# A change to a kernel

A Trainium2 kernel in raw Bass. Each change is traced through the code before it is run; then its result is given, and at the end why.

## The inputs

From the reference program:

~~~python
D_MODEL = 2048
BATCH = 1
SEQ = 256
DEPTH = 1
HEAD_DIM = 64
NSA_WIDTH = D_MODEL // 2
NSA_HEADS = NSA_WIDTH // HEAD_DIM
NSA_KV_HEADS = NSA_HEADS // 4
NSA_KV_WIDTH = NSA_KV_HEADS * HEAD_DIM
CMP_BLOCK = 32
CMP_STRIDE = 16
CMP_HIDDEN = 4 * HEAD_DIM
SEL_BLOCK = 64
SEL_TOPK = 16
WINDOW = 512
Q_BLOCK = 128
SEL_FORCE = 1.0e4
MLSTM_WIDTH = D_MODEL // 4
MLSTM_HEADS = 4
MLSTM_HEAD_DIM = MLSTM_WIDTH // MLSTM_HEADS
MLSTM_CHUNK = 64
MLSTM_CONV = 4
CONV_CHANNELS = D_MODEL // 4
CONV_WIDTH = 31
MIX_WIDTH = NSA_WIDTH + MLSTM_WIDTH + CONV_CHANNELS
IN_SPLITS = (NSA_WIDTH, NSA_KV_WIDTH, NSA_KV_WIDTH, NSA_KV_WIDTH, NSA_KV_WIDTH, NSA_KV_WIDTH, NSA_KV_WIDTH, 3 * NSA_HEADS, MLSTM_WIDTH, MLSTM_WIDTH, MLSTM_WIDTH, MLSTM_WIDTH, MLSTM_HEADS, MLSTM_HEADS, 2 * CONV_CHANNELS)
IN_WIDTH = sum(IN_SPLITS)
N_GROUPS = 4
EXPERTS_PER_GROUP = 8
N_EXPERTS = N_GROUPS * EXPERTS_PER_GROUP
EXPERT_HIDDEN = D_MODEL // 4
TOP_K_INNER = 2
MOE_BLOCK = 128
NORM_EPS = 1e-6
~~~

The reference program's inputs, by name, type and shape:

~~~text
x: float32 [1, 256, 2048]
attn_norm_g: float32 [1, 2048]
w_in: float32 [1, 2048, 5688]
cmp_pos_k: float32 [1, 32, 64]
cmp_w1_k: float32 [1, 2048, 256]
cmp_w2_k: float32 [1, 256, 64]
cmp_pos_v: float32 [1, 32, 64]
cmp_w1_v: float32 [1, 2048, 256]
cmp_w2_v: float32 [1, 256, 64]
nsa_out_g: float32 [1, 1024]
mlstm_conv_w: float32 [1, 4, 1024]
mlstm_conv_b: float32 [1, 1024]
mlstm_i_bias: float32 [1, 4]
mlstm_f_bias: float32 [1, 4]
mlstm_out_g: float32 [1, 512]
conv_w: float32 [1, 31, 512]
conv_b: float32 [1, 512]
conv_ln_g: float32 [1, 512]
conv_ln_b: float32 [1, 512]
w_out: float32 [1, 2048, 2048]
ffn_norm_g: float32 [1, 2048]
router_w_group: float32 [1, 2048, 4]
router_b_group: float32 [1, 4]
router_w_expert: float32 [1, 2048, 32]
router_b_expert: float32 [1, 4, 8]
expert_w_gate: float32 [1, 32, 2048, 512]
expert_w_up: float32 [1, 32, 2048, 512]
expert_w_down: float32 [1, 32, 512, 2048]
final_norm_g: float32 [2048]
~~~

## The kernel

This version passes the check below. Parts that the changes do not touch are left out, as marked.

~~~python
from contextlib import ExitStack
import concourse.bass as bass
import numpy as np
from concourse import mybir
F32 = mybir.dt.float32
I32 = mybir.dt.int32
ALU = mybir.AluOpType
ACT = mybir.ActivationFunctionType
AX = mybir.AxisListType.X
P = 128
T = 256
TT = T // P
D = 2048
# ... lines 14 to 23 left out
SLOTS = 64
RING = 6
CHUNKS = 6
BLOCKS = 9
KINDS = {"fixed": [64, 64], "twin": [64, 64], "pair": [64, 64], "mixed": [64, 32, 32], "small": [32] * 4}
GROUP_ORDER = ["fixed", "small", "mixed", "twin", "mixed", "mixed", "mixed", "mixed", "mixed", "mixed", "small"]
QUADS = [KINDS[kind] for kind in GROUP_ORDER]
STATIC = 2
STEP = [(q, i) for q, quad in enumerate(QUADS) for i in range(len(quad))]
NV = len(STEP)
FIRST = [STEP.index((q, 0)) for q in range(len(QUADS))]
GATHER_LATE = [GROUP_ORDER[q] in ("fixed", "twin") for q in range(len(QUADS))]
TWIN_BANK = 3
TWIN = FIRST[GROUP_ORDER.index("twin")]
WIDTH_AT = [width for quad in QUADS for width in quad]
LOAD = [v - (v > TWIN) for v in range(NV)]
def ranks():
    wide, small = 1, 1 + sum(w == 64 for q in range(1, len(QUADS)) if GROUP_ORDER[q] != "twin" for w in QUADS[q])
    for s in range(NV):
        if s < STATIC:
            yield E - STATIC + s
        elif s in (TWIN, TWIN + 1):
            yield 0
        elif WIDTH_AT[s] == 64:
# ... lines 48 to 53 left out
def column_of(s):
    q, i = STEP[s]
    return sum(QUADS[q][:i])
def place_of(s):
    return STEP[s][0] % 2, column_of(s)
def scatters_at(s):
    q, i = STEP[s]
    twin = STEP[TWIN][0]
    if q in (0, twin):
        return []
    if q == twin + 1:
# ... lines 65 to 82 stand in the diff
    return max([m for m in range(n) if ADDS[m][3] == cols], default=-1) + 1
PAR_DMAS = 14
ROUTER_DMAS = 11
OV_PE, OV_ACT, OV_DVE = 16, 13, 5
OV_BANK = [4, 2, 4, 2]
OV_BUF = 1
# ... lines 89 to 91 left out
SMALL = WIDTH["gate"] + WIDTH["mi"] + WIDTH["mf"]
SLABS = ["cg0", "cg1", "ca0", "ca1", "mq0", "mq1", "mk0", "mk1", "small", "kc0", "vc0", "ks0", "kw0",
         "w1k", "w1v", "vs0", "q0", "q1", "q2", "q3", "vw0", "mv0", "mv1", "mo0", "mo1"]
def projection_units():
    units = []
    for n, name in enumerate(SLABS):
        part, s = (name, 0) if name in ("small", "w1k", "w1v") else (name[:-1], int(name[-1]))
        if part in ("small", "mv", "mo", "vs", "vw"):
            units += [(n, part, "rows", s, t) for t in range(TT)]
        elif part in ("w1k", "w1v"):
            if part == "w1v":
                units.append((n, part, "hidden", 0, 0))
        elif part == "q":
# ... lines 105 to 157 left out
def build(nc, x, attn_norm_g, w_in, cmp_pos_k, cmp_w1_k, cmp_w2_k, cmp_pos_v, cmp_w1_v, cmp_w2_v, nsa_out_g,
# ... lines 159 to 161 left out
    with ExitStack() as ctx:
# ... lines 163 to 166 left out
        PS = ctx.enter_context(nc.psum_tensor("PS", [P, 8, 512], F32))
# ... lines 168 to 170 left out
        ident = sb("ident", [P, P])
        ones = sb("ones", [P, P])
        upto = sb("upto", [P, P])
        before = sb("before", [P, P])
# ... lines 175 to 187 left out
        mix = mb("mix", [P, DK, T])
# ... lines 189 to 192 left out
        hT = mb("hT", [P, DK, T])
        nsa_q = mb("nsa_q", [P, 8, T])
# ... lines 195 to 229 left out
        Y2 = sb("Y2", [P, 2, D])
# ... lines 231 to 233 left out
        selw = sb("selw", [P, TT, P])
        SW = sb("SW", [P, 2, T])
# ... lines 236 to 239 left out
        ro = sb("ro", [P, 12, TT, E])
# ... lines 241 to 244 left out
        rank_p = sb("rank_p", [P, TT, NV])
        wgt_p = sb("wgt_p", [P, TT, NV])
        rw_t = sb("rw_t", [E, 2 * TT, P])
        perm = sb("perm", [E, NV])
        sort_k = sb("sort_k", [E, 3, NV])
        order_i = sb("order_i", [1, NV], I32)
# ... lines 251 to 253 left out
        rank_at = sb("rank_at", [E, NV])
        width_at = sb("width_at", [E, NV])
        twin_off = sb("twin_off", [P, NV])
        ovt = sb("ovt", [E, 7])
        own = sb("own", [E, 3, BLOCKS])
        blk_f = sb("blk_f", [P, 3 * BLOCKS])
        blk_i = sb("blk_i", [1, 3 * BLOCKS + 1], I32)
        blk_n = sb("blk_n", [1, 1])
        slot_1 = sb("slot_1", [P, SLOTS])
        spare_halves = [spare[:, 0:2048], spare[:, 2048:4096]]
        aside_halves = [fin_g[:, :], XG[:, 1, :, :].rearrange("p k n -> p (k n)")]
# ... lines 265 to 270 stand in the diff
        w2_loaded = sem("w2_loaded")
        bias_loaded = sem("bias_loaded")
        router_loaded = sem("router_loaded")
        gain_loaded = sem("gain_loaded")
        fing_loaded = sem("fing_loaded")
        w_loaded = [sem(f"w_loaded{s}") for s in range(RING)]
# ... lines 277 to 374 left out
        selw_ready = sem("selw_ready")
# ... lines 376 to 378 left out
        w_used = [sem(f"w_used{c}") for c in range(CHUNKS)]
        h_saved = sem("h_saved")
        h_turned_e = sem("h_turned_e")
        silu_done = sem("silu_done")
        hid_ready = sem("hid_ready")
        y_saved_a = sem("y_saved_a")
        y_saved_d = sem("y_saved_d")
        sw_filled = sem("sw_filled")
        sw_saved = sem("sw_saved")
        sc_filled = sem("sc_filled")
        sc_added = sem("sc_added")
# ... lines 390 to 442 left out
        def _(sp):
# ... lines 444 to 461 left out
            def load_chunk(e, n, c):
                g = CHUNKS * n + c
                if n and held_by(g) is not None:
                    m, d = divmod(held_by(g), CHUNKS)
                    sp.wait_ge(w_used[d], m + 1)
# ... lines 467 to 469 left out
            for m, pair in enumerate(OUT_SLOTS):
# ... lines 471 to 478 left out
                for half, s in enumerate(pair):
                    cols = slice(512 * m + 256 * half, 512 * m + 256 * half + 256)
                    for p in range(2):
                        for g in range(2):
                            sp.dma_start(ring[64 * g:64 * g + 64, s, 4 * p:4 * p + 4, :],
                                         wo_heads[p, g, :, :, cols]).then_inc(w_loaded[pair[0]], 16)
                    sp.dma_start(ring[:, s, 8:16, :], wo_rest[:, :, cols]).then_inc(w_loaded[pair[0]], 16)
# ... lines 486 to 500 left out
            sp.wait_ge(w_used[2], 2)
# ... lines 502 to 504 left out
            with sp.If(wanted > 0):
                with sp.Fori(0, BLOCKS) as b:
                    with sp.If(wanted > b):
                        e = sp.value_load(blk_i[0:1, bass.ds(b, 1)], min_val=0, max_val=E - 1)
                        for c in range(CHUNKS):
                            sp.wait_ge(w_used[c], E)
# ... lines 511 to 518 left out
            for t in range(TT):
                for cols in range(2):
                    sp.wait_ge(fin_ready[2 * t + cols], 1)
                    sp.dma_start(out[0, t * P:(t + 1) * P, 1024 * cols:1024 * (cols + 1)],
                                 x1[:, t, 1024 * cols:1024 * (cols + 1)]).then_inc(stored, 16)
            sp.wait_ge(stored, 16 * 2 * TT)
        @block.gpsimd
        def _(pool):
# ... lines 527 to 602 left out
            for h in range(2):
                pool.tensor_tensor(fold4[:, 32 * h:32 * h + 32], ident[:, 64 * h:64 * h + 32],
                                   ident[:, 64 * h + 32:64 * h + 64], ALU.add).then_inc(slots_ready, 1)
        @block.tensor
        def _(pe):
            def keep_warm(bank, times, n=14):
                for _ in range(times):
                    pe.matmul(PS[:, bank, 0:n * (EG + E)], ones[:, :],
                              roww[:, 0:n, :].rearrange("p k n -> p (k n)"), start=True, stop=True)
# ... lines 612 to 628 left out
            pe.matmul(PS[:, 1, 0:T], ones[:, :], diag[:, 0, 0:T], start=True, stop=True).then_inc(rstd_spread, 1)
# ... lines 630 to 722 left out
            def project(u):
# ... lines 724 to 735 left out
                for k in range(DK):
                    if u == 0:
                        pe.wait_ge(hT_ready, k + 1)
                    if kind == "rows":
                        cols = SMALL if part == "small" else 256
# ... lines 741 to 777 left out
            def scores(s, steps):
                p, t = STEPS[s]
                for i in range(HPG):
                    for c0, c1 in ((0, 272), (272, 528))[:t + 1]:
                        if pairs[0]:
                            pe.wait_ge(biased, 2 * pairs[0])
                        for g in range(2):
                            rows = slice(64 * g, 64 * g + 64)
# ... lines 786 to 909 left out
            keep_warm(4, 5)
            pe.wait_ge(picks_ready, 1)
            A = ro[:, 0, :, :]
# ... lines 913 to 920 left out
            def sort_turn():
                pe.wait_ge(wgt_ready, 1)
                for j, table in enumerate((rank, wgt)):
                    for t in range(TT):
                        mm = pe.transpose(PS[0:E, 5, (2 * j + t) * P:(2 * j + t + 1) * P], table[:, t, :], ident[:, :])
                mm.then_inc(sort_turned, 1)
            def sort_spreads():
                pe.wait_ge(sort_ready, 1)
                for j in range(2 * TT):
                    pe.matmul(PS[:, 4, 64 * j:64 * j + NV], rw_t[:, j, :], perm[:, :], start=True, stop=True)
                pe.matmul(PS[0:1, 4, 256:256 + NV], row_id[:, :], perm[:, :], start=True, stop=True)\
# ... lines 932 to 949 left out
            def gate_up(c, part=0, column=0, width=SLOTS, slot=None, bank=0):
                w = [half.rearrange("p (j n) -> p j n", j=4)
                     for half in halves_of(CHUNK_SLOT[c] if slot is None else slot)]
                for j in range(4):
                    for u in range(2):
                        mm = pe.matmul(PS[64 * u:64 * u + width, bank, :], XG[:, part, 4 * c + j, column:column + width],
                                       w[u][:, j, :], start=(c == 0 and j == 0), stop=(c == 3 and j == 3))
                return mm
            def gate_up_small(c, part, column, slot):
                w = [half.rearrange("p (j n) -> p j n", j=4) for half in halves_of(slot)]
# ... lines 960 to 967 left out
            def hidden_turn(width=SLOTS):
                for k in range(4):
                    if width == 32:
                        mm = pe.matmul(PS[:, 1, k * P:k * P + 64], Hs[:, k * P:(k + 1) * P], fold4[:, :],
                                       start=True, stop=True)
                        continue
                    mm = pe.transpose(PS[:, 1, k * P:(k + 1) * P], Hs[:, k * P:(k + 1) * P], ident[:, :])
                return mm
            def down(c, width=SLOTS, slot=None):
                slot = CHUNK_SLOT[c] if slot is None else slot
                w = whole(slot).rearrange("p (j n) -> p j n", j=2)
                for j in range(2):
                    k = 2 * (c - 4) + j
                    for b in range(2):
                        for half in range(2):
                            mm = pe.matmul(PS[64 * half:64 * half + width, 2 + b, :], hTe[:, k, 0:width],
                                           w[:, j, half * 1024 + b * 512:half * 1024 + (b + 1) * 512],
                                           start=(k == 0), stop=(k == 3))
                return mm
            def down_small(c, slot):
                w = whole(slot).rearrange("p (j n) -> p j n", j=2)
                for j in range(2):
                    k = 2 * (c - 4) + j
                    for b in range(4):
                        mm = pe.matmul(PS[32 * b:32 * b + 32, 2, :], hTe[:, k, 0:32], w[:, j, 512 * b:512 * b + 512],
                                       start=(k == 0), stop=(k == 3))
                return mm
            turns = [0]
            def scatter(n, blocks=(0, 1)):
                at, buf, t, cols = ADDS[n]
                if 0 in blocks:
                    pe.wait_ge(y_saved_a, filled_by(n))
                    pe.wait_ge(y_saved_d, filled_by(n))
# ... lines 1001 to 1009 stand in the diff
                q = STEP[s][0]
                n = added_at(s + 1)
                pe.wait_ge(selw_ready, q + 1)
                if added_by(n, 1):
                    pe.wait_ge(sc_added, added_by(n, 1))
                for t in range(TT):
# ... lines 1016 to 1021 stand in the diff
                return SLOT_OF[g]
            def gate_ups(s, c):
                part, column = STEP[s][0] % 2, column_of(s)
                if WIDTH_AT[s] == 32:
                    mm = gate_up_small(c, part, column, chunk_here(s, c))
                else:
                    mm = gate_up(c, part, column, WIDTH_AT[s], chunk_here(s, c))
                mm.then_inc(w_used[c], 1)
            def twin_gates(c):
                q, slot = STEP[TWIN][0], chunk_here(TWIN, c)
# ... lines 1032 to 1034 left out
                gate_up(c, q % 2, SLOTS, SLOTS, slot, TWIN_BANK).then_inc(w_used[c], 1)
            def turned_hidden(s):
                ahead, behind = split_adds(s)
                for n in ahead:
                    scatter(n)
                if not ahead and behind:
                    scatter(behind[0], (0,))
                pe.wait_ge(h_saved, s + 1)
                if s:
                    pe.wait_ge(hid_ready, s)
                if s == STATIC:
                    pe.wait_ge(slots_ready, 4)
                hidden_turn(WIDTH_AT[s]).then_inc(h_turned_e, 1)
                if not ahead and behind:
                    scatter(behind[0], (1,))
                elif behind:
                    for n in behind:
                        scatter(n)
            def downs(s):
                pe.wait_ge(hid_ready, s + 1)
                if s:
                    pe.wait_ge(y_saved_a, s)
                    pe.wait_ge(y_saved_d, s)
                for c in range(4, 6):
                    if WIDTH_AT[s] == 32:
                        mm = down_small(c, chunk_here(s, c))
                    else:
                        mm = down(c, WIDTH_AT[s], chunk_here(s, c))
                    if s != TWIN:
                        mm.then_inc(w_used[c], 1)
                    elif c == 5:
                        mm.then_inc(twin_down, 1)
            def gather_room(q):
                pe.wait_ge(sel_ready, TT * (q + 1))
                pe.wait_ge(sw_saved, q)
                if added_by(added_at(FIRST[q]), 1):
                    pe.wait_ge(sc_added, added_by(added_at(FIRST[q]), 1))
# ... lines 1072 to 1075 left out
            def first_gate_ups(q):
                if q:
                    if FIRST[q] == TWIN:
                        wide = max(s for s in range(TWIN) if WIDTH_AT[s] == SLOTS)
                        pe.wait_ge(y_saved_a, wide + 1)
                        pe.wait_ge(y_saved_d, wide + 1)
# ... lines 1082 to 1088 left out
                keep_warm(7, 1, 8)
# ... lines 1090 to 1112 left out
            def next_gather(s, late):
                q, i = STEP[s]
                if i == len(QUADS[q]) - 1 and q + 1 < len(QUADS) and GATHER_LATE[q] == late:
                    gather_all(q + 1)
            for s in range(NV):
# ... lines 1118 to 1121 left out
                if s == FIRST[1] - 1:
                    gather_room(1)
                    gather(1, 0)
                    gather(1, 1)
                    turned_hidden(s)
                    gather(1, 2)
                    gather(1, 3)
                    downs(s)
# ... lines 1130 to 1135 stand in the diff
                    pe.wait_ge(h_saved, s + 2)
                downs(s)
# ... lines 1138 to 1143 stand in the diff
                    with pe.If(wanted > b):
                        pe.wait_ge(ov_sel, b + 1)
                        pe.wait_ge(sc_added, NG - 4)
                        pe.wait_ge(y_saved_a, NV)
                        pe.wait_ge(y_saved_d, NV)
                        for f in range(8):
# ... lines 1150 to 1157 left out
                        for t in range(TT):
                            if t == 0:
                                pe.wait_ge(ov_act, b * OV_ACT + 7)
                            mm = pe.transpose(PS[:, 6, t * P:(t + 1) * P], selw[:, t, 0:P], ident[:, :])
# ... lines 1162 to 1168 left out
                        hidden_turn().then_inc(ov_pe, 1)
# ... lines 1170 to 1174 left out
                        keep_warm(0, 2)
                        pe.wait_ge(ov_act, b * OV_ACT + 13)
                        for i in range(4):
                            t, cols = i // 2, i % 2
                            if i >= 2:
                                pe.wait_ge(ov_dve, b * OV_DVE + i)
                            for c in range(2):
                                mm = pe.matmul(PS[:, OV_BANK[i] + c, :], SW[0:SLOTS, OV_BUF, t * P:(t + 1) * P],
                                               Y2[0:SLOTS, OV_BUF, (2 * cols + c) * 512:(2 * cols + c + 1) * 512],
                                               start=True, stop=True)
                            mm.then_inc(ov_pe, 1)
# ... lines 1186 to 1196 stand in the diff
                act.dma_start(dst, src).then_inc(done, 16)
            def at(name, n):
                return prow[PAR[name]:PAR[name] + n, :]
            load_rows(at("attn_g", 16), attn_norm_g[0].rearrange("(r c) -> r c", c=P))
            heads_g = nsa_out_g[0].rearrange("(p g i d) -> p g i d", p=2, g=2, i=HPG)
# ... lines 1202 to 1205 left out
            load_rows(at("ml_g", 4), mlstm_out_g[0].rearrange("(r c) -> r c", c=P))
            load_rows(at("mconv_w", 32), mlstm_conv_w[0].rearrange("k (r c) -> (k r) c", c=P))
            load_rows(at("mconv_b", 8), mlstm_conv_b[0].rearrange("(r c) -> r c", c=P))
            load_rows(at("conv_b", 4), conv_b[0].rearrange("(r c) -> r c", c=P))
            load_rows(at("ln_g", 4), conv_ln_g[0].rearrange("(r c) -> r c", c=P))
            load_rows(at("ln_b", 4), conv_ln_b[0].rearrange("(r c) -> r c", c=P))
            load_rows(at("pos_k", 16), cmp_pos_k[0].rearrange("(r l) d -> r (l d)", l=2))
            load_rows(at("pos_v", 16), cmp_pos_v[0].rearrange("(r l) d -> r (l d)", l=2))
# ... lines 1214 to 1253 left out
            def ln_std():
                act.wait_ge(ln_sq, 1)
                act.activation(pT[:, 0, 0:T], PS[:, 6, 0:T], ACT.Sqrt, bias=LN_EPS_C).then_inc(ln_root, 1)
# ... lines 1257 to 1272 left out
            def mlstm_saves():
                act.wait_ge(den_ready, 1)
                for h in range(ML_H):
                    act.wait_ge(s_turned, h + 1)
                    act.activation(gmb[:, h, :, :], PS[:, 4 + h, 0:3 * P].rearrange("p (a b) -> p a b", a=3), ACT.Copy)\
# ... lines 1278 to 1284 left out
            def mlstm_result():
                for h in range(ML_H):
                    act.wait_ge(hm_turned, 2 * (h // 2) + 2)
                    act.activation(mix[:, 8 + h, :], PS[:, 2 + h // 2, h % 2 * T:h % 2 * T + T], ACT.Copy,
                                   scale=par[:, PAR["ml_g"] + h:PAR["ml_g"] + h + 1]).then_inc(hm_out, 1)
            @piece
            def hidden_save():
                act.wait_ge(hid_turned, 1)
                act.activation(hid[:, 256:512], PS[:, 4, 0:256], ACT.Copy).then_inc(hidT_ready, 1)
            @piece
            def compressed_save():
# ... lines 1296 to 1299 left out
                act.activation(vcs[0:CMP_N, :, :], PS[0:CMP_N, 6, 0:256].rearrange("n (g d) -> n g d", g=GROUPS),
                               ACT.Copy).then_inc(cmp_saved, 1)
# ... lines 1302 to 1363 left out
            def turned_saves(s, j):
                br, k = BLOCKS_OF[s][j]
                n = PAIRS_BY[s] + j
                rows = P if br < 2 else 16
                for g in range(2):
# ... lines 1369 to 1371 left out
                    act.activation(pT_of[n % 2][0:rows, g, :], PS[0:rows, 4 + g, :], ACT.Copy).then_inc(pT_ready, 1)
            def head_saves(s):
                p, t = STEPS[s]
                act.wait_ge(pv_done, PAIRS_BY[s + 1])
                act.activation(mix[:, 4 * p:4 * p + 4, t * P:(t + 1) * P],
                               PS[:, 6 + s % 2, :].rearrange("d (i q) -> d i q", i=HPG), ACT.Copy).then_inc(o_saved, 1)
# ... lines 1378 to 1408 left out
            def copy_chunk(m):
                for f in range(2 * m, 2 * m + 2):
                    act.wait_ge(xn_turned, f + 1)
                    act.activation(xnT[:, 2 * f:2 * f + 2, :], PS[:, 2 + f % 2, :].rearrange("p (k n) -> p k n", k=2),
                                   ACT.Copy).then_inc(xnT_ready, 1)
# ... lines 1414 to 1428 left out
            act.activation(lg_t[64:64 + EG + E, :], PS[64:64 + EG + E, 0, 0:T], ACT.Copy).then_inc(logits_saved, 1)
# ... lines 1430 to 1432 left out
            act.activation(flat, flat, ACT.Copy, scale=st[:, 9:10]).then_inc(xn_ready, 1)
            act.wait_ge(route_max, 1)
            act.activation(rt[:, 10, :], rt[:, 9, :], ACT.Exp, bias=ZERO_C).then_inc(route_exp, 1)
            act.activation(ro[:, 7, :, 0:EG], ro[:, 6, :, 0:EG], ACT.Exp, bias=ZERO_C).then_inc(route_exp, 1)
            def save_gather(q, f):
                act.activation(XG[:, q % 2, 2 * f:2 * f + 2, :], PS[:, 6 + f % 2, 0:T].rearrange("p (k n) -> p k n", k=2),
                               ACT.Copy).then_inc(g_saved, 1)
            def save_overflow(f):
                act.activation(XG[:, 0, 2 * f:2 * f + 2, 0:SLOTS],
                               PS[:, 6 + f % 2, :].rearrange("p (k n) -> p k n", k=2)[:, :, 0:SLOTS],
                               ACT.Copy).then_inc(ov_act, 1)
            HT = PS[:, 1, :].rearrange("p (k n) -> p k n", k=4)
            def hidden(s):
                if s == TWIN:
                    act.wait_ge(twin_gate, 1)
                else:
                    act.wait_ge(w_used[3], LOAD[s] + 1)
                act.activation(Hs[:, :], PS[:, TWIN_BANK if s == TWIN + 1 else 0, :], ACT.Copy).then_inc(h_saved, 1)
            def gated(s):
                act.wait_ge(h_turned_e, s + 1)
                if s:
                    act.wait_ge(hid_ready, s)
                act.activation(sg[:, :, 0:WIDTH_AT[s]], HT[:, :, 0:WIDTH_AT[s]], ACT.Silu, bias=ZERO_C)\
                    .then_inc(silu_done, 1)
            def result(s):
                if s == TWIN:
                    act.wait_ge(twin_down, 1)
# ... lines 1460 to 1465 stand in the diff
                    mm.then_inc(y_saved_a, 1)
                    return
                act.activation(Y2[r:r + WIDTH_AT[s], buf, 0:1024],
                               PS[0:WIDTH_AT[s], 2:4, :].rearrange("p a b -> p (a b)"), ACT.Copy).then_inc(y_saved_a, 1)
            def weights(q):
                act.wait_ge(sw_filled, q + 1)
                act.activation(SW[:, q % 2, :], PS[:, 6, 0:T], ACT.Copy).then_inc(sw_saved, 1)
# ... lines 1473 to 1476 left out
            for s in range(NV):
# ... lines 1478 to 1482 left out
                if s == FIRST[1] - 1:
# ... lines 1484 to 1488 left out
                    continue
                gated(s)
                if s == TWIN:
                    hidden(s + 1)
                last = i == len(QUADS[q]) - 1 and q + 1 < len(QUADS)
                if last and not GATHER_LATE[q]:
                    gathered(q + 1)
# ... lines 1496 to 1501 stand in the diff
            wanted = act.value_load(blk_i[0:1, 3 * BLOCKS:3 * BLOCKS + 1], min_val=0, max_val=BLOCKS)
            with act.If(wanted > 0):
                with act.Fori(0, BLOCKS) as b:
                    with act.If(wanted > b):
                        for f in range(8):
# ... lines 1507 to 1509 left out
                        act.activation(SW[0:64, OV_BUF, :], PS[0:64, 6, 0:T], ACT.Copy).then_inc(ov_act, 1)
                        act.wait_ge(ov_pe, b * OV_PE + 10)
                        act.activation(Hs[:, :], PS[:, 0, :], ACT.Copy).then_inc(ov_act, 1)
# ... lines 1513 to 1515 left out
                        for half in range(2):
                            act.activation(Y2[0:64, OV_BUF, 1024 * half:1024 * (half + 1)],
                                           PS[64 * half:64 * half + 64, 2:4, :].rearrange("p a b -> p (a b)"),
                                           ACT.Copy).then_inc(ov_act, 1)
# ... lines 1520 to 1525 left out
            for n in range(4):
                t, cols = n // 2, n % 2
                act.wait_ge(sc_added, NG - 3 + n)
                act.activation(square[:, 1024 * n:1024 * (n + 1)], x1[:, t, 1024 * cols:1024 * (cols + 1)], ACT.Square,
                               bias=ZERO_C, accum_out=ssq[:, t, cols:cols + 1]).then_inc(fin_ssq, 1)
                if cols == 1:
# ... lines 1532 to 1535 left out
        def _(dve):
# ... lines 1537 to 1545 left out
            dve.tensor_tensor(diag[:, 0, 0:T].rearrange("p (t n) -> p t n", t=TT),
                              ident[:, :].unsqueeze(1).broadcast_to([P, TT, P]),
                              st[:, 4:6].unsqueeze(2).broadcast_to([P, TT, P]), ALU.mult).then_inc(rstd_diag, 1)
# ... lines 1549 to 1551 left out
            rstd_b = pT[:, 0, 0:T]
            dve.wait_ge(rstd_spread, 1)
            step(dve.tensor_copy(rstd_b, PS[:, 1, 0:T]))
            dve.wait_ge(par_saved, 2)
            for k in range(DK):
                dve.wait_ge(h_turned, k // 2 + 1)
                dve.scalar_tensor_tensor(out=hT[:, k, :], in0=PS[:, 2 + (k // 2) % 6, (k % 2) * T:(k % 2 + 1) * T],
# ... lines 1559 to 1563 left out
            for j in range(TAPS):
                for c in range(CT):
                    src, w = cin[:, c, j:j + T], taps[:, j * CT + c:j * CT + c + 1]
# ... lines 1567 to 1573 left out
            def key_taps(first, last):
                for j in range(first, last):
                    for c in range(8):
                        src = m_in[:, c, j:j + T]
# ... lines 1578 to 1588 left out
            step(dve.tensor_tensor(fi, fi, fi_b[:, :].unsqueeze(1).broadcast_to([P, TT, 8]), ALU.add))
# ... lines 1590 to 1604 left out
            dve.tensor_tensor(cacc, cacc, pT[:, 0:1, 0:T].broadcast_to([P, CT, T]), ALU.mult).then_inc(ln_done, 1)
# ... lines 1606 to 1659 left out
            def biases(s):
# ... lines 1661 to 1685 left out
                dve.tensor_tensor(sc_c[:, u, :, :, :], sc_c[:, u, :, :, :],
                                  low.unsqueeze(3).broadcast_to([P, 2, HPG, 16]), ALU.add).then_inc(cmp_shifted, 1)
# ... lines 1688 to 1722 left out
            def mlstm_heads():
                dve.wait_ge(mo_gated, 1)
                dve.wait_ge(den_ready, 1)
                for h in range(ML_H):
                    dve.wait_ge(num_done, h + 1)
                    for t in range(TT):
                        c = h % 2 * T + t * P
# ... lines 1730 to 1737 left out
            def mlstm_norm():
                dve.wait_ge(hm_root, 1)
                step(dve.reciprocal(ml[:, 11, :, :], ml[:, 11, :, :]))
                dve.tensor_tensor(mo_v, mo_v, ml[:, 11, :, :].unsqueeze(3).broadcast_to([P, TT, ML_H, P]), ALU.mult)\
# ... lines 1742 to 1761 left out
            dve.tensor_tensor(roww[:, :, :], roww[:, :, :],
                              ffn_gc[:, :, :].rearrange("p c j -> p (c j)").unsqueeze(2)
                              .broadcast_to([P, DK, EG + E]), ALU.mult).then_inc(roww_ready, 1)
# ... lines 1765 to 1788 left out
            dve.tensor_copy(lg_t[0:EG + E, :], PS[0:EG + E, 0, 0:T]).then_inc(logits_saved, 1)
            dve.wait_ge(logits_done, 1)
            step(dve.tensor_tensor(lg[:, :, :], PS[:, 5, 0:128].rearrange("p (t n) -> p t n", t=TT)[:, :, 0:EG + E],
                                   st[:, 8:10].unsqueeze(2).broadcast_to([P, TT, EG + E]), ALU.mult))
            step(dve.tensor_tensor(lg[:, :, :], lg[:, :, :],
                                   rout_b[:, :].unsqueeze(1).broadcast_to([P, TT, EG + E]), ALU.add))
            Lg, Le = lg[:, :, 0:EG], ro[:, 1, :, :]
            def wide(v, n):
                return rt[:, v, :].unsqueeze(2).broadcast_to([P, TT, n])
            def pick(one, scores_, top, n, low):
                step(dve.tensor_reduce(rt[:, top, :], scores_, AX, ALU.max))
                step(dve.tensor_tensor(one, scores_, wide(top, n), ALU.is_equal))
                step(dve.tensor_tensor(one, one, low.unsqueeze(1).broadcast_to([P, TT, n]), ALU.mult))
                step(dve.tensor_reduce(rt[:, 15, :], one, AX, ALU.max))
                step(dve.tensor_tensor(one, one, wide(15, n), ALU.is_equal))
            og = ro[:, 9, :, 0:EG]
            pick(og, Lg, 0, EG, countdown[:, 0:EG])
            step(dve.tensor_scalar(ro[:, 11, :, 0:EG], og, -NEG, NEG, ALU.mult, ALU.add))
            step(dve.tensor_tensor(Le.rearrange("p t (g e) -> p t g e", g=EG),
                                   lg[:, :, EG:EG + E].rearrange("p t (g e) -> p t g e", g=EG),
                                   ro[:, 11, :, 0:EG].unsqueeze(3).broadcast_to([P, TT, EG, EI]), ALU.add))
            one1, one2, rest = ro[:, 2, :, :], ro[:, 3, :, :], ro[:, 4, :, :]
# ... lines 1811 to 1813 left out
            A = ro[:, 0, :, :]
            dve.tensor_tensor(A, one1, one2, ALU.add).then_inc(picks_ready, 1)
            step(dve.tensor_tensor(ro[:, 6, :, 0:EG], Lg, wide(0, EG), ALU.subtract))
            dve.tensor_tensor(rt[:, 9, :], rt[:, 2, :], rt[:, 1, :], ALU.subtract).then_inc(route_max, 1)
            dve.wait_ge(ranks_done, 1)
            rk = PS[:, 5, 0:128].rearrange("p (t n) -> p t n", t=TT)[:, :, 0:E]
            step(dve.scalar_tensor_tensor(out=rank[:, :, :], in0=rk, scalar=1.0, in1=A, op0=ALU.add, op1=ALU.mult))
            HT = PS[:, 1, :].rearrange("p (k n) -> p k n", k=4)
            def add_scattered(n):
# ... lines 1823 to 1829 stand in the diff
                while left:
                    n = 1
                    while n < left and WIDTH_AT[s + n] == WIDTH_AT[s]:
                        n += 1
                    yield (s if q else E - STATIC), column_of(s), n, WIDTH_AT[s]
                    s, left = s + n, left - n
            def select(q):
                table = rank_p if q else rank
                for t in range(TT):
                    for v, col, n, w in runs(q):
                        ins = dve.tensor_tensor(
                            sel[:, t, col:col + n * w].rearrange("p (a b) -> p a b", a=n),
                            slot_1[:, 0:w].unsqueeze(1).broadcast_to([P, n, w]),
                            table[:, t, v:v + n].unsqueeze(2).broadcast_to([P, n, w]), ALU.is_equal)
                    ins.then_inc(sel_ready, 1)
            def weigh(q):
                table = wgt_p if q else wgt
                dve.wait_ge(sel_ready, TT * (q + 1))
                for t in range(TT):
                    for v, col, n, w in runs(q):
                        ins = dve.tensor_tensor(
                            selw[:, t, col:col + n * w].rearrange("p (a b) -> p a b", a=n),
                            sel[:, t, col:col + n * w].rearrange("p (a b) -> p a b", a=n),
                            table[:, t, v:v + n].unsqueeze(2).broadcast_to([P, n, w]), ALU.mult)
                ins.then_inc(selw_ready, 1)
# ... lines 1855 to 1881 left out
            step(dve.tensor_reduce(rt[:, 3, :], ro[:, 7, :, 0:EG], AX, ALU.add))
# ... lines 1883 to 1887 left out
            step(dve.tensor_tensor(ro[:, 5, :, :], one1, wide(7, E), ALU.mult))
            step(dve.tensor_tensor(ro[:, 10, :, :], one2, wide(8, E), ALU.mult))
            dve.tensor_tensor(wgt[:, :, :], ro[:, 5, :, :], ro[:, 10, :, :], ALU.add).then_inc(wgt_ready, 1)
# ... lines 1891 to 1896 left out
            dve.tensor_copy(order_i[:, :], PS[0:1, 4, 256:256 + NV]).then_inc(order_ready, 1)
            step(dve.tensor_tensor(rank_p[:, :, :], spread_t[:, 0, :, 0:NV],
                                   twin_off[:, :].unsqueeze(1).broadcast_to([P, TT, NV]), ALU.add))
            step(dve.tensor_copy(wgt_p[:, :, :], spread_t[:, 1, :, 0:NV]))
# ... lines 1901 to 1917 left out
            for s in range(NV):
                q, i = STEP[s]
                w, (buf, r) = WIDTH_AT[s], place_of(s)
                ahead, behind = split_adds(s)
                for n in ahead:
                    add_scattered(n)
                dve.wait_ge(silu_done, s + 1)
                up = w if w == 32 else SLOTS
                dve.tensor_tensor(hTe[:, :, 0:w], HT[:, :, up:up + w], sg[:, :, 0:w], ALU.mult).then_inc(hid_ready, 1)
                for n in behind:
                    add_scattered(n)
                if s == TWIN:
# ... lines 1930 to 1942 stand in the diff
                    weigh(q + 1)
            dve.wait_ge(blocks_ready, 3)
            wanted = dve.value_load(blk_i[0:1, 3 * BLOCKS:3 * BLOCKS + 1], min_val=0, max_val=BLOCKS)
            with dve.If(wanted > 0):
                with dve.Fori(0, BLOCKS) as b:
                    with dve.If(wanted > b):
                        e = dve.value_load(blk_i[0:1, bass.ds(b, 1)], min_val=0, max_val=E - 1)
                        for t in range(TT):
                            dve.scalar_tensor_tensor(out=sel[:, t, 0:SLOTS], in0=slot_id[:, :],
                                                     scalar=blk_f[:, bass.ds(b + BLOCKS, 1)],
                                                     in1=rank[:, t, bass.ds(e, 1)].broadcast_to([P, SLOTS]),
                                                     op0=ALU.add, op1=ALU.is_equal).then_inc(ov_step, 1)
                        dve.wait_ge(ov_step, b * TT + TT)
                        for t in range(TT):
                            ins = dve.tensor_tensor(selw[:, t, 0:SLOTS], sel[:, t, 0:SLOTS],
                                                    wgt[:, t, bass.ds(e, 1)].broadcast_to([P, SLOTS]), ALU.mult)
# ... lines 1959 to 1980 left out
            def final(t, cols):
                dve.wait_ge(fin_rstd, t + 1)
                y = x1[:, t, 1024 * cols:1024 * (cols + 1)]
                dve.scalar_tensor_tensor(out=y, in0=y, scalar=st[:, 14 + t:15 + t],
                                         in1=fin_g[:, 1024 * cols:1024 * (cols + 1)], op0=ALU.mult, op1=ALU.mult)\
                    .then_inc(fin_ready[2 * t + cols], 1)
            for n in range(4):
                add_scattered(NG - 4 + n)
# ... lines 1989 to 2002 left out
_OUTS = [((1, T, D), 'float32')]
# ... lines 2004 to 2021 left out
~~~

## The check

Each version is built for the chip and then run in the instruction-level simulator with its race detector on. The run must end, and the outputs must be finite and agree with the reference within bounds. A version can fail by a data race, a semaphore race, a deadlock, NaN or inf, wrong values, a read of memory that it has not written, or a refusal by the build. The simulator fills memory that was never written with NaN and refuses most reads of bytes that still belong to an earlier tile. The race detector takes semaphore waits and drains, with what follows from them, as order. Queue order serves between TensorE's matmuls and transposes, except in the row-tile case below; on another engine it does not order a compute instruction's write after an earlier compute instruction's read, whatever the distance. It also counts as data races, when nothing orders them, two engines on one PSUM bank and 32-partition quadrant, reads included; two matmuls from different row tiles of one tiling mode into one bank and quadrant; and two Pool instructions in which different Q7 cores both read or both write the same 16 partitions, the cores being counted from each operand's start partition. A wait on an engine's compute instruction covers its earlier compute instructions. Most reads of SBUF or PSUM bytes last written under another tensor's name are refused, padding included.

## Change 1, to the kernel above

~~~diff
--- before.py
+++ after.py
@@ -65,18 +65,25 @@
         put_off = [(q % 2, t, cols) for t in range(TT) for cols in (1, 0)]
         late = [((q - 1) % 2, t, cols) for t in range(TT) for cols in (1, 0)]
         return [put_off, late[0:2], late[2:4]][i]
+    if q == len(QUADS) - 1:
+        ahead = [((0, 1), (0, 0)), ((1, 1),), ((1, 0),), ()][i]
+        return [((q - 1) % 2, t, cols) for t, cols in ahead]
     todo = {2: [((0, 1), (0, 0)), ((1, 1), (1, 0))], 3: [((0, 1), (0, 0)), ((1, 1),), ((1, 0),)],
             4: [((0, 1),), ((1, 1),), ((0, 0),), ((1, 0),)]}[len(QUADS[q])][i]
     return [((q - 1) % 2, t, cols) for t, cols in todo]
 ADDS = [(s, *g) for s in range(NV) for g in scatters_at(s)]
 ADDS += [(NV, (len(QUADS) - 1) % 2, t, cols) for t in range(TT) for cols in range(2)]
+EARLY = len(ADDS) - 4
+ADDS[EARLY:EARLY] = [(NV - 1, (len(QUADS) - 1) % 2, t, cols) for t in range(TT) for cols in (1, 0)]
 ADDS_AT = [[n for n, g in enumerate(ADDS) if g[0] == s] for s in range(NV + 1)]
 NG = len(ADDS)
+HELD = P - WIDTH_AT[-1]
 def added_at(s):
     return len([g for g in ADDS if g[0] < s])
 def split_adds(s):
     n = ADDS_AT[s]
-    return n[:len(n) // 2], n[len(n) // 2:]
+    half = 0 if s == NV - 1 else len(n) // 2
+    return n[:half], n[half:]
 def filled_by(n):
     return max(s for s in range(ADDS[n][0]) if place_of(s)[0] == ADDS[n][1]) + 1
 def added_by(n, cols):
@@ -265,6 +272,8 @@
         xnT = XG[:, :, :, :].rearrange("p a k n -> p (a k n)").rearrange("p (k n) -> p k n", k=DK)
         lg_t = sg[:, :, :].rearrange("p a b -> p (a b)")
         fold = hTe[:, 0, 0:EG + E]
+        past_picks = ro[:, :, :, :].rearrange("p a t n -> p (a t n)")
+        last_sw, last_y = past_picks[:, 0:T], past_picks[:, T:T + 512]
         x_loaded = [sem(f"x_loaded{t}") for t in range(TT)]
         par_loaded = sem("par_loaded")
         small_loaded = sem("small_loaded")
@@ -1001,9 +1010,10 @@
                     pe.wait_ge(sw_saved, turns[0])
                     if added_by(n, cols):
                         pe.wait_ge(sc_added, added_by(n, cols))
+                rows = HELD if at == NV - 1 else P
                 for b in blocks:
-                    mm = pe.matmul(PS[:, 4 + 2 * cols + b, :], SW[:, buf, t * P:(t + 1) * P],
-                                   Y2[:, buf, (2 * cols + b) * 512:(2 * cols + b + 1) * 512], start=True, stop=True)
+                    mm = pe.matmul(PS[:, 4 + 2 * cols + b, :], SW[0:rows, buf, t * P:(t + 1) * P],
+                                   Y2[0:rows, buf, (2 * cols + b) * 512:(2 * cols + b + 1) * 512], start=True, stop=True)
                 if 1 in blocks:
                     mm.then_inc(sc_filled, 1)
             def turn_weights(s):
@@ -1016,6 +1026,24 @@
                     mm = pe.transpose(PS[:, 6, t * P:(t + 1) * P], selw[:, t, :], ident[:, :])
                 mm.then_inc(sw_filled, 1)
                 turns[0] += 1
+            def turn_last_weights():
+                pe.wait_ge(selw_ready, len(QUADS) + 1)
+                pe.wait_ge(sw_saved, len(QUADS))
+                pe.wait_ge(sc_added, added_by(added_at(NV - 2), 1))
+                for t in range(TT):
+                    mm = pe.transpose(PS[:, 6, t * P:(t + 1) * P], selw[:, t, :], ident[:, :])
+                mm.then_inc(sw_filled, 1)
+            def scatter_last():
+                pe.wait_ge(y_saved_a, NV)
+                pe.wait_ge(y_saved_d, NV)
+                pe.wait_ge(sw_saved, len(QUADS) + 1)
+                pe.wait_ge(sc_added, NG - 4)
+                for t in range(TT):
+                    for b in range(4):
+                        mm = pe.matmul(PS[:, 4 * (1 - t) + b, :], last_sw[32 * b:32 * b + 32, t * P:(t + 1) * P],
+                                       last_y[32 * b:32 * b + 32, :], start=True, stop=True)
+                        if b % 2:
+                            mm.then_inc(sc_filled, 1)
             def chunk_here(s, c):
                 g = CHUNKS * LOAD[s] + c
                 pe.wait_ge(e_loaded[SLOT_OF[g]], PLACED[g] + (slot_total + [0, 0, 0])[SLOT_OF[g]])
@@ -1130,6 +1158,20 @@
                     for f in range(4, 8):
                         gather(1, f)
                     continue
+                if s == NV - 1:
+                    pe.wait_ge(h_saved, s + 1)
+                    pe.wait_ge(hid_ready, s)
+                    hidden_turn(32).then_inc(h_turned_e, 1)
+                    scatter(EARLY)
+                    scatter(EARLY + 1)
+                    pe.wait_ge(hid_ready, s + 1)
+                    pe.wait_ge(y_saved_a, s)
+                    pe.wait_ge(y_saved_d, s)
+                    down_small(4, chunk_here(s, 4)).then_inc(w_used[4], 1)
+                    scatter(EARLY + 2)
+                    scatter(EARLY + 3)
+                    down_small(5, chunk_here(s, 5)).then_inc(w_used[5], 1)
+                    continue
                 turned_hidden(s)
                 next_gather(s, False)
                 if s == TWIN:
@@ -1138,6 +1180,8 @@
                 if STEP[s][1] == 0:
                     turn_weights(s)
                 next_gather(s, True)
+                if s == NV - 3:
+                    turn_last_weights()
             wanted = pe.value_load(blk_i[0:1, 3 * BLOCKS:3 * BLOCKS + 1], min_val=0, max_val=BLOCKS)
             with pe.If(wanted > 0):
                 with pe.Fori(0, BLOCKS) as b:
@@ -1186,11 +1230,10 @@
                         pe.wait_ge(ov_end, b + 1)
                         pe.sem_inc(ov_left, 1)
                     with pe.Else():
-                        keep_warm(0, 1)
+                        keep_warm(3, 1)
                         pe.sem_inc(ov_pe, OV_PE)
-            keep_warm(0, 1)
-            for n in ADDS_AT[NV]:
-                scatter(n)
+            keep_warm(3, 1)
+            scatter_last()
         @block.scalar
         def _(act):
             def load_rows(dst, src, done=par_loaded):
@@ -1460,6 +1503,9 @@
                 else:
                     act.wait_ge(w_used[5], LOAD[s] + 1)
                 buf, r = place_of(s)
+                if s == NV - 1:
+                    act.activation(last_y[:, 0:256], PS[:, 2, 0:256], ACT.Copy).then_inc(y_saved_a, 1)
+                    return
                 if WIDTH_AT[s] == 32:
                     for b in range(2):
                         mm = act.activation(Y2[r:r + 32, buf, 512 * b:512 * b + 512], PS[32 * b:32 * b + 32, 2, :], ACT.Copy)
@@ -1496,6 +1542,9 @@
                 result(s)
                 if i == 0:
                     weights(q)
+                if s == NV - 3:
+                    act.wait_ge(sw_filled, len(QUADS) + 1)
+                    act.activation(last_sw, PS[:, 6, 0:T], ACT.Copy).then_inc(sw_saved, 1)
                 if last and GATHER_LATE[q]:
                     gathered(q + 1)
             act.wait_ge(blocks_ready, 3)
@@ -1823,7 +1872,8 @@
                 at, buf, t, cols = ADDS[n]
                 dve.wait_ge(sc_filled, n + 1)
                 y = x1[:, t, cols * 1024:(cols + 1) * 1024]
-                dve.tensor_tensor(y, PS[:, 4 + 2 * cols:6 + 2 * cols, :].rearrange("p a b -> p (a b)"), y,
+                bank = 4 + 2 * cols if at < NV else 4 * (1 - t) + 2 * cols
+                dve.tensor_tensor(y, PS[:, bank:bank + 2, :].rearrange("p a b -> p (a b)"), y,
                                   ALU.add).then_inc(sc_added, 1)
             def runs(q):
                 s, left = FIRST[q], len(QUADS[q])
@@ -1930,13 +1980,20 @@
                     dve.wait_ge(twin_down, 1)
                 else:
                     dve.wait_ge(w_used[5], LOAD[s] + 1)
-                if w == 32:
+                if s == NV - 1:
+                    dve.tensor_copy(last_y[:, 256:512], PS[:, 2, 256:512]).then_inc(y_saved_d, 1)
+                elif w == 32:
                     for b in (2, 3):
                         ins = dve.tensor_copy(Y2[r:r + 32, buf, 512 * b:512 * b + 512], PS[32 * b:32 * b + 32, 2, :])
                     ins.then_inc(y_saved_d, 1)
                 else:
                     dve.tensor_copy(Y2[r:r + w, buf, 1024:2048],
                                     PS[64:64 + w, 2:4, :].rearrange("p a b -> p (a b)")).then_inc(y_saved_d, 1)
+                if s == NV - 4:
+                    dve.wait_ge(sw_filled, len(QUADS))
+                    dve.tensor_copy(selw[:, :, 0:HELD].rearrange("p t (a n) -> p t a n", n=32),
+                                    selw[:, :, HELD:P].unsqueeze(2).broadcast_to([P, TT, HELD // 32, 32]))\
+                        .then_inc(selw_ready, 1)
                 if i == len(QUADS[q]) - 2 and q + 1 < len(QUADS):
                     dve.wait_ge(sw_filled, q + 1)
                     select(q + 1)
~~~

### Trace

1. Hunks in order.
- Schedule: the last quad's scatters become 2, 1, 1, 0; four EARLY adds are inserted at s = NV-1; HELD and `split_adds` change.
- Views: `last_sw` and `last_y` alias `ro`.
- PE `scatter`: K rows become HELD for EARLY adds.
- PE: new `turn_last_weights` (bank 6, `sw_filled`) and `scatter_last` (banks 0 to 7, `sc_filled`).
- PE loop: separate branch for s = NV-1; `turn_last_weights` is called at NV-3.
- PE tail: `keep_warm` moves from bank 0 to bank 3; `scatter_last` replaces the scatter loop.
- ACT `result`: at NV-1 it reads bank 2 columns 0:256 into `last_y`.
- ACT loop: saves `last_sw` at NV-3.
- DVE `add_scattered`: final bank becomes `4 * (1 - t) + 2 * cols`.
- DVE loop: at NV-1 it reads bank 2 columns 256:512; at NV-4 it replicates `selw` and increments `selw_ready`.

2. Numbers. GROUP_ORDER gives 2+4+3+2+6*3+4 = 33 steps, so NV = 33. There are 11 quads. The last is q = 10, s = 29..32, parity 0, columns 0, 32, 64, 96. HELD = 128-32 = 96. `ro` holds 12*2*32 = 768 floats per partition, and T+512 = 768, so both views fit exactly.

3. Does `filled_by` suit the EARLY adds? For at = 32 and buf 0, the largest s below 32 with parity 0 is 31, giving 32. Rows 0:96 hold experts 29, 30 and 31, already saved then. Row slice 0:96 excludes expert 32. The bookkeeping matches.

4. Replication of `selw` at s = 29. DVE waits `sw_filled` 11, incremented by `turn_weights(29)` at the end of PE's s = 29. That call waits `selw_ready` 11, `sw_saved` and `sc_added` for adds below s = 30. DVE performs both adds of s = 29 before its Y copy, so nothing circular arises. The source is DVE's own earlier `weigh(10)` output; the path `selw_ready` 11, PE, `sw_filled` 11 orders it by semaphore. The destination 0:96 is free, because the transposes have completed. Shapes: [P,2,1,32] broadcast to [P,2,3,32] agrees with the output.

5. `turn_last_weights` at s = 30 waits `selw_ready` 12 (step 4), `sw_saved` 11 (ACT `weights(10)` at s = 29) and `sc_added` for the s = 30 cols 1 add. That add is behind-type and DVE does it before its s = 30 Y copy. ACT, after `result(30)`, waits `sw_filled` 12 and writes `last_sw`. All waits can be met.

6. Can a scatter overwrite bank 6 before ACT reads it? `turns[0]` stays 11, so `scatter(EARLY)` waits only `sw_saved` 11. The s = 31 scatter is cols 0, banks 4 and 5. `scatter(EARLY)` also runs `pe.wait_ge(y_saved_a, filled_by(n))` with 32, reached by `result(31)`, which ACT issues after the `last_sw` activation. A wait on an engine's compute instruction covers its earlier compute instructions, so that line closes it.

7. PE at s = 32. `hidden_turn(32)` waits `h_saved` 33 and `hid_ready` 32. ACT `gated(32)` then feeds `silu_done` 33, and DVE, with `half = 0`, has no ahead adds, so `hid_ready` reaches 33. DVE next runs the four EARLY adds. `scatter(EARLY + 2)` needs the cols 1 add EARLY, issued by PE beforehand and reachable by DVE. `down_small(5)` follows, giving `w_used[5]`. No cycle is visible; code before the new branch (the left-out start of the loop body) is not shown.

8. Reading the last result. PE `down_small` writes `PS[32 * b:32 * b + 32, 2, :]` for b = 0..3, so bank 2 is filled in all four quadrants. Before the change ACT read b = 0, 1 (partitions 0:64) and DVE read b = 2, 3 (partitions 64:128): same bank, disjoint quadrants.
Now ACT has `act.activation(last_y[:, 0:256], PS[:, 2, 0:256], ACT.Copy)` and DVE has `dve.tensor_copy(last_y[:, 256:512], PS[:, 2, 256:512])`. Both cover partitions 0:128 of bank 2. The columns are disjoint, the bank × quadrant pairs are not. The Trainium skill's PSUM page says colliding accesses by two engines on one bank and quadrant count, reads against reads and disjoint columns included.

9. Does any wait order the two? ACT: `act.wait_ge(w_used[5], LOAD[s] + 1)`, LOAD[32] = 31, value 32. DVE: `dve.wait_ge(w_used[5], LOAD[s] + 1)`, the same 32. The increment comes from one PE matmul and releases both. ACT increments `y_saved_a` and DVE does not wait on it; DVE increments `y_saved_d` and ACT does not wait on it. DVE's EARLY adds precede its copy, but they do not order that copy against ACT's. The pair is unordered on every run.

10. Remaining places. `scatter_last` with t = 0 uses banks 4 to 7 and with t = 1 banks 0 to 3, one row tile per bank, after `sc_added` NG-4 and `y_saved` 33 on both engines. DVE banks agree: t = 0, cols 1 gives 6, 7 and t = 1, cols 1 gives 2, 3. `scatter_last` increments `sc_filled` twice per t, four in all, in the ADDS order t0c0, t0c1, t1c0, t1c1. `last_y[32b]` holds output columns 512b, paired with replicated weights at the same partitions, so values are right. `keep_warm(3, 1)` writes bank 3, last read by the s = 26 results, which `y_saved` 32 covers. It comes from a full-height matmul, a different tiling mode from the later 32-row tile.

11. Could something else be met earlier? The aliasing of `ro` follows routing reads; DVE and PE ones are covered by later waits. Pool reads, if any, lie in left-out lines. No illegal operand shows in the new copies.

12. Weighing: the schedule, semaphores and arithmetic hold, and the only fault found is the shared bank 2 read by ACT and DVE at s = 32, present on every schedule. The forecast is a data race reported as a PSUM bank conflict between those two reads.

Verdict before the run: it fails with a data race (chance of passing: 4 in 100).

### Result

The version failed with a data race.

~~~text
PsumBankConflict: PSUM bank conflict (core 0): Activation READ(PS) and the earlier DVE READ(PS) both use PSUM bank 2, partitions 0-31, and nothing orders them: the earlier instruction is DVE instruction #738 and engine Activation is only synchronized with DVE instructions through #735.
Prior Instruction I-8713 : DVE TensorCopy wait:S[w_used5]>=32 out=[dt.float32@ro_set+512:[[768, 128], [1, 256]]] in=[dt.float32@PS_set+1280:[[4096, 128], [1, 256]]]  update:S[y_saved_d]++1
Current Instruction I-7333 : ACT Activation wait:S[w_used5]>=32 out=[dt.float32@ro_set+256:[[768, 128], [1, 256]]] in=[dt.float32@PS_set+1024:[[4096, 128], [1, 256]], 0, 1, 0] func=ActivationFunctionType.Copy  update:S[y_saved_a]++1
~~~

## Trying a fix

Steps 8 and 9 found this: ACT's copy from `@PS_set+1024` and DVE's from `@PS_set+1280` both read bank 2 over 128 partitions after `w_used5` 32, unordered. Splitting by partitions, 0:64 and 64:128, instead of columns keeps both copies parallel and one instruction each.

~~~diff
--- before.py
+++ after.py
@@ -1505,5 +1505,5 @@
                 buf, r = place_of(s)
                 if s == NV - 1:
-                    act.activation(last_y[:, 0:256], PS[:, 2, 0:256], ACT.Copy).then_inc(y_saved_a, 1)
+                    act.activation(last_y[0:64, :], PS[0:64, 2, :], ACT.Copy).then_inc(y_saved_a, 1)
                     return
                 if WIDTH_AT[s] == 32:
@@ -1982,5 +1982,5 @@
                     dve.wait_ge(w_used[5], LOAD[s] + 1)
                 if s == NV - 1:
-                    dve.tensor_copy(last_y[:, 256:512], PS[:, 2, 256:512]).then_inc(y_saved_d, 1)
+                    dve.tensor_copy(last_y[64:128, :], PS[64:128, 2, :]).then_inc(y_saved_d, 1)
                 elif w == 32:
                     for b in (2, 3):
~~~

ACT then touches quadrants 0 and 1 of bank 2 and DVE quadrants 2 and 3, so no bank and quadrant is shared. Together they still fill all 128 partitions and 512 columns of `last_y`, and `scatter_last` waits for both. Semaphore counts stay. The remaining risk lies behind the first failure: the row tiles of `scatter_last`, `keep_warm(3, 1)` and left-out overflow lines, none of which shows a fault in the printed code. Chance of passing: 88 in 100.

The patched version passed the check.

The run confirms that the split by partitions ends the conflict and that no further fault stops the check; the patched version was not run on a chip. The patch cures the fault: ACT and DVE no longer share a quadrant of bank 2. It adds no wait, and the two copies stay free to overlap, one instruction on each engine. It gives up only the change's split by columns: each copy now covers 512 columns on 64 partitions, where the change had 256 columns on 128. No run tested the change's other hunks alone.

## Why change 1 failed

The deciding rule, stated in the check and in the Trainium skill's PSUM page, goes by bank and quadrant, reads against reads included. Before the change the 32-wide path had the same simultaneous wait, and its split by partitions protected it.

A chip would be harmed too where the reads overlap: the skill page reports ScalarE and VectorE reads colliding at disjoint columns, with status 1004 and mostly wrong data. This kernel was not run on a chip.

The trace in hindsight. The forecast was right, and by the right cause; steps 8 and 9 decided it. Two side statements are false, and neither touches the verdict. Step 4 says that `turn_weights` waits on `sw_saved`; its printed body waits only on `selw_ready` and `sc_added`, and the `sw_saved` wait stands in `scatter` and in the new `turn_last_weights`. Step 10 says that bank 3 is last read by the s = 26 results; that holds only where no overflow block runs, since the overflow branch of ACT reads `PS[64 * half:64 * half + 64, 2:4, :]`.

The pass of the patched version supports, in the simulator, the conclusions of steps 3 to 7 and 10 on the replicated weights, `last_sw`, the EARLY adds and the bank order, all of which the patch leaves unchanged. Step 11 rested on left-out lines for the earlier users of `ro`, and step 7 on an unseen start of the loop body; that pass shows no fault in either place in the simulator.

To carry over. When a PSUM evacuation shared by ScalarE and VectorE is re-split, check the 32-partition quadrants each engine reads, not the columns, and look for a wait between the two if any quadrant of a bank is common.
